# A change to a kernel

A Trainium2 kernel in Tile. Each change is traced through the code before it is run; then its result is given, and at the end why.

## The inputs

From the reference program:

~~~python
D_MODEL = 1024
BATCH = 1
SEQ = 2048
DEPTH = 1
MIX_WIDTH = D_MODEL
HEAD_DIM = 64
ATTN_WIDTH = MIX_WIDTH // 2
N_Q_HEADS = ATTN_WIDTH // HEAD_DIM
N_KV_HEADS = 2
KV_WIDTH = N_KV_HEADS * HEAD_DIM
TOK_WIDTH = MIX_WIDTH - ATTN_WIDTH
N_TOK_HEADS = TOK_WIDTH // HEAD_DIM
N_IN = ATTN_WIDTH + 2 * KV_WIDTH + 2 * TOK_WIDTH
CHUNK = 128
Q_BLOCK = 128
GRID_W = 64
ROPE_THETA = 10000.0
D_FF = 2816
CONV_W = 3
N_MOD = 6
EPS = 1e-6
kernel_name = "hybrid_attn_gmlp_convffn_encoder_layer"
_drawn_inputs = setup_inputs
def setup_inputs(seed: int = 0) -> dict:
    key = jax.random.key(seed)
    ks = jax.random.split(key, 24)
    f32 = jnp.float32
    L, D = DEPTH, D_MODEL
    def nrm(k, shape, scale):
        return jax.random.normal(k, shape, f32) * scale
    def gain(k, shape):
        return 1.0 + 0.05 * jax.random.normal(k, shape, f32)
    return {
        "x": nrm(ks[0], (BATCH, SEQ, D), 1.0),
        "c": nrm(ks[1], (BATCH, D), 1.0),
        "w_ada": nrm(ks[2], (L, D, N_MOD * D), 0.5 * D ** -0.5),
        "b_ada": nrm(ks[3], (L, N_MOD * D), 0.01),
        "g_norm1": gain(ks[4], (L, D)),
        "w_in": nrm(ks[5], (L, D, N_IN), D ** -0.5),
        "g_q": gain(ks[6], (L, HEAD_DIM)),
        "g_k": gain(ks[7], (L, HEAD_DIM)),
        "g_tok_v": gain(ks[8], (L, HEAD_DIM)),
        "w_s": nrm(ks[9], (L, N_TOK_HEADS, CHUNK, CHUNK), CHUNK ** -0.5),
        "b_s": 1.0 + nrm(ks[10], (L, N_TOK_HEADS, CHUNK), 0.01),
        "g_attn_out": gain(ks[11], (L, ATTN_WIDTH)),
        "g_tok_out": gain(ks[12], (L, TOK_WIDTH)),
        "w_out": nrm(ks[13], (L, MIX_WIDTH, D), MIX_WIDTH ** -0.5),
        "g_norm2": gain(ks[14], (L, D)),
        "w_up": nrm(ks[15], (L, D, 2 * D_FF), D ** -0.5),
        "w_conv": nrm(ks[16], (L, CONV_W, 2 * D_FF), CONV_W ** -0.5),
        "b_conv": nrm(ks[17], (L, 2 * D_FF), 0.01),
        "w_down": nrm(ks[18], (L, D_FF, D), D_FF ** -0.5),
        "g_final": gain(ks[19], (D,)),
    }
def setup_inputs(seed=0):
    import zlib
    import numpy as np
    out = dict(_drawn_inputs(seed))
    spreads = {}
    factors = {'b_ada': 3.893,
     'g_norm1': 4.34,
     'g_q': 8.0,
     'g_k': 8.0,
     'g_tok_v': 8.0,
     'b_s': 8.0,
     'g_attn_out': 5.425,
     'g_tok_out': 5.475,
     'g_norm2': 4.156,
     'b_conv': 8.0}
    for name, (base, spread) in spreads.items():
        noise = np.random.default_rng([zlib.crc32(name.encode()), seed]).standard_normal(out[name].shape)
        drawn = base * np.exp(spread * noise) if base else spread * noise
        out[name] = __import__('jax').numpy.asarray(drawn.astype(out[name].dtype))
    for name, factor in factors.items():
        out[name] = (out[name] * factor).astype(out[name].dtype)
    return out
~~~

## The kernel

This version passes the check below. Parts that the changes do not touch are left out, as marked.

~~~python
from contextlib import ExitStack
import concourse.bass as bass
import concourse.tile as tile
from concourse import mybir
from concourse.masks import make_identity
from concourse._compat import with_exitstack
F32 = mybir.dt.float32
F32R = mybir.dt.float32r
AF = mybir.ActivationFunctionType
ALU = mybir.AluOpType
AX = mybir.AxisListType
PSUM = bass.MemoryType.PSUM
DRAM = bass.MemoryType.DRAM
P = 128
S = 2048
D = 1024
NT = S // P
KT = D // P
NH = 8
NKV = 2
HD = 64
QB = 512
NB = S // QB
TPB = QB // P
HB = 256
NSB = S // HB
TPH = HB // P
QKV = 768
# ... lines 29 to 34 stand in the diff
SCALE = HD ** -0.5
V_C, V_BADA, V_G1, V_G2, V_GMIX, V_WCONV, V_BCONV, V_BS = 0, 8, 56, 64, 72, 80, 212, 256
NV = 264
R_GF, R_BG1, R_BG2, R_GQK, R_GV = 0, 1024, 2048, 3072, 3712
NR = 4224
@with_exitstack
def tile_encoder_layer(
    ctx: ExitStack,
    tc: tile.TileContext,
# ... lines 44 to 52 left out
    rope: bass.AP,
    out: bass.AP,
):
    nc = tc.nc
    const = ctx.enter_context(tc.tile_pool(name="const", bufs=1))
    dram = ctx.enter_context(tc.tile_pool(name="dram", bufs=1, space=DRAM))
    ident = const.tile([P, P], F32, name="ident")
    make_identity(nc, ident)
    ones = const.tile([P, P], F32, name="ones")
# ... lines 62 to 67 stand in the diff
    ql_d = [dram.tile([P, 4, QB], F32, name=f"ql_d{b}") for b in range(NB)]
    kh_d = dram.tile([P, S], F32, name="kh_d")
    kl_d = dram.tile([P, S], F32, name="kl_d")
    v_d = dram.tile([P, NT, NKV, 2 * HD], F32, name="v_d")
    gu_d = dram.tile([P, NT, 512], F32, name="gu_d")
    gv_d = dram.tile([P, NT, 512], F32, name="gv_d")
    tok_d = dram.tile([P, NT, 512], F32, name="tok_d")
    x2_d = dram.tile([P, NT, D], F32, name="x2_d")
    xn_d = [dram.tile([P, KT, HALF], F32, name=f"xn_d{h}") for h in range(NHALF)]
    g_d = dram.tile([NJ, P, S], F32, name="g_d")
    def rms_factor(pool, ss, n, width, name, bufs=None):
        r = pool.tile([P, n], F32, name=name, bufs=bufs)
        nc.gpsimd.tensor_scalar(out=r, in0=ss, scalar1=1.0 / width, scalar2=EPS, op0=ALU.mult, op1=ALU.add)
        nc.gpsimd.tensor_tensor(out=r, in0=r, in1=mhalf[:, 0:n], op=ALU.pow)
        return r
    def matmul3(ps, ah, al, bh, bl, first, last):
        nc.tensor.matmul(ps, lhsT=ah, rhs=bh, start=first, stop=False)
        nc.tensor.matmul(ps, lhsT=ah, rhs=bl, start=False, stop=False)
        nc.tensor.matmul(ps, lhsT=al, rhs=bh, start=False, stop=last)
    silu_c = const.tile([P, KT], F32, name="silu_c")
    nc.scalar.activation(out=silu_c, in_=vec[:, V_C:V_C + KT], func=AF.Silu)
    gate1_d = dram.tile([P, D], F32, name="gate1_d")
    gate2_d = dram.tile([P, D], F32, name="gate2_d")
    def ada_columns(lo, n, accs, wa_tile):
        w_ = n // len(accs)
        for kt in range(KT):
            w = wa_tile()
            nc.sync.dma_start(out=w[:, 0:n], in_=w_ada[kt * P:(kt + 1) * P, lo:lo + n])
            for c, acc in enumerate(accs):
                wc = w[:, c * w_:(c + 1) * w_]
                if kt == 0:
                    nc.vector.tensor_scalar(out=acc, in0=wc, scalar1=silu_c[:, 0:1], scalar2=None, op0=ALU.mult)
                else:
                    nc.vector.scalar_tensor_tensor(
                        out=acc, in0=wc, scalar=silu_c[:, kt:kt + 1], in1=acc, op0=ALU.mult, op1=ALU.add)
            yield
    def ada_to_partitions(ps, accs, lo, name):
        m, per = KT, KT // len(accs)
        for j in range(m):
            acc = accs[j // per]
            nc.tensor.matmul(ps[:, j:j + 1], lhsT=acc[:, (j % per) * P:(j % per + 1) * P], rhs=ones[:, 0:1],
                             start=True, stop=True)
        o = const.tile([P, m], F32, name=name)
        nc.vector.tensor_tensor(out=o, in0=ps[:, 0:m], in1=vec[:, V_BADA + lo // P:V_BADA + lo // P + m], op=ALU.add)
        return o
    def gains(mod_sc, g_at, name):
        o = const.tile([P, KT], F32, name=name)
        nc.vector.scalar_tensor_tensor(
            out=o, in0=mod_sc, scalar=1.0, in1=vec[:, g_at:g_at + KT], op0=ALU.add, op1=ALU.mult)
# ... lines 117 to 122 stand in the diff
    pps = p1.enter_context(tc.tile_pool(name="pps1", bufs=2, space=PSUM))
    def load_x(sb):
        xs = []
        for i in range(TPH):
            t = sb * TPH + i
            xt = wk.tile([P, D], F32, name="xt", tag="xt", bufs=4)
            nc.sync.dma_start(out=xt, in_=x[t * P:(t + 1) * P, :])
            xs.append(xt)
        return xs
    def wa_tile():
        return wk.tile([P, D], F32, name="wa", tag="xt", bufs=4)
    accs = [wk.tile([P, 512], F32, name=f"acc_c{c}", tag="qkA") for c in range(2)]
    for _ in ada_columns(D, D, accs, wa_tile):
# ... lines 136 to 139 left out
    for _ in ada_columns(0, D, accs, wa_tile):
        pass
    b1 = ada_to_partitions(pps.tile([P, 512], F32, name="ps_s1", tag="tp"), accs, 0, "b1")
    xs = load_x(0)
    wAh, wAl, wBh, wBl = [], [], [], []
    def split_weights(pool, kt, lo, n, tag, hs, ls):
        raw = wk.tile([P, D], F32, name=f"raw{tag}{kt}", tag="xt", bufs=4)
# ... lines 147 to 149 left out
        nc.scalar.copy(out=h, in_=raw[:, 0:n])
# ... lines 151 to 153 left out
    for kt in range(KT):
# ... lines 155 to 159 left out
    def norm_x(xs):
        ss = wk.tile([P, TPH], F32, name="ssx")
        for i in range(TPH):
            junk = wk.tile([P, D], mybir.dt.bfloat16, name="junk", tag="h32")
            nc.scalar.activation(out=junk, in_=xs[i], func=AF.Square, accum_out=ss[:, i:i + 1])
        r = rms_factor(wk, ss, TPH, D, "rx")
        for i in range(TPH):
            nc.vector.tensor_scalar(out=xs[i], in0=xs[i], scalar1=r[:, i:i + 1], scalar2=None, op0=ALU.mult)
    def h_pair(sb, xs, kp):
        tp = pps.tile([P, 2, HB], F32, name="tpx", tag="tp")
        h32 = wk.tile([P, 2, HB], F32, name="h32", tag="h32")
        for k in range(2):
            kt = 2 * kp + k
            for i in range(TPH):
                nc.tensor.transpose(out=tp[:, k, i * P:(i + 1) * P], in_=xs[i][:, kt * P:(kt + 1) * P], identity=ident)
            nc.scalar.activation(out=h32[:, k, :], in_=tp[:, k, :], func=AF.Identity, scale=s1[:, kt:kt + 1],
                                 bias=b1[:, kt:kt + 1])
        h = wk.tile([P, 2, HB], F32R, name=f"Hh{sb}_{kp}", tag="Hh", bufs=8)
        l = wk.tile([P, 2, HB], F32R, name=f"Hl{sb}_{kp}", tag="Hl", bufs=8)
        nc.scalar.copy(out=h, in_=h32)
        nc.vector.tensor_tensor(out=l, in0=h32, in1=h.bitcast(F32), op=ALU.subtract)
        return h, l
    def project(ps, H, i, wh, wl, lo, hi):
        tok = slice(i * P, (i + 1) * P)
        for kt in range(KT):
            h, l = H[kt // 2]
            matmul3(ps[:, lo:hi], h[:, kt % 2, tok], l[:, kt % 2, tok], wh[kt][:, lo:hi], wl[kt][:, lo:hi],
                    kt == 0, kt == KT - 1)
# ... lines 188 to 201 left out
        nc.scalar.copy(out=vt[:, :, HD:2 * HD], in_=vps)
# ... lines 203 to 218 left out
    def qk_transposes(t, qk):
        b, c = t // TPB, slice((t % TPB) * P, (t % TPB + 1) * P)
        tp = pps.tile([P, 512], F32, name="tpq", tag="tp")
# ... lines 222 to 226 left out
        nc.scalar.copy(out=qh, in_=tv)
# ... lines 228 to 230 left out
        tk = pps.tile([P, 512], F32, name="tpk", tag="tp")
# ... lines 232 to 234 left out
        nc.scalar.copy(out=kh, in_=tk[:, 0:P])
# ... lines 236 to 238 left out
    def z_post(t, ps):
        v = wk.tile([P, 512], F32, name="v")
        nc.scalar.activation(out=v, in_=ps[:, 512:1024], func=AF.Gelu_apprx_tanh)
        u = wk.tile([P, 512], F32, name="u")
        nc.scalar.activation(out=u, in_=ps[:, 0:512], func=AF.Gelu_apprx_tanh)
        nc.sync.dma_start(out=gu_d[:, t], in_=u)
        sq = wk.tile([P, 512], F32, name="sqv", tag="qkA")
        nc.scalar.activation(out=sq, in_=v, func=AF.Square)
        s8 = wk.tile([P, NH], F32, name="s8")
        nc.vector.tensor_reduce(out=s8, in_=sq.rearrange("p (h d) -> p h d", d=HD), axis=AX.X, op=ALU.add)
        r8 = rms_factor(wk, s8, NH, HD, "r8")
        v3 = v.rearrange("p (h d) -> p h d", d=HD)
# ... lines 251 to 308 stand in the diff
        nc.sync.dma_start(out=K1[i][HD:P, :].bitcast(F32), in_=kl_d[hd, :])
        nc.sync.dma_start(out=K2[i][0:HD, :].bitcast(F32), in_=kh_d[hd, :])
        nc.vector.tensor_scalar(
            out=K2[i][HD:HD + 1, :].rearrange("p (a q) -> p a q", q=P),
            in0=ones[HD:HD + 1, :].unsqueeze(1).broadcast_to([1, NT, P]),
            scalar1=-1.0, scalar2=None, op0=ALU.mult)
# ... lines 315 to 321 stand in the diff
            nc.sync.dma_start(out=ws_raw, in_=w_sT)
            wsh = ep.tile([P, NH, P], F32R, name="wsh", bufs=1)
            wsl = ep.tile([P, NH, P], F32R, name="wsl", bufs=1)
            nc.scalar.copy(out=wsh, in_=ws_raw)
            nc.vector.tensor_tensor(out=wsl, in0=ws_raw, in1=wsh.bitcast(F32), op=ALU.subtract)
            yield
            for sb in range(NSB):
                ts = slice(sb * TPH, (sb + 1) * TPH)
                v = ep.tile([P, TPH, 512], F32, name="ev")
# ... lines 331 to 338 left out
                for q in range(2):
                    tp = ps_m.tile([P, 4, TPH, HD], F32, name="tpe", tag="m")
# ... lines 341 to 344 left out
                    for k in range(4):
                        hd = 4 * q + k
                        hs = slice(hd * HD, (hd + 1) * HD)
                        nc.vector.scalar_tensor_tensor(
                            out=u[:, :, hs], in0=tp[:, k], scalar=vec[:, V_BS + hd:V_BS + hd + 1], in1=u[:, :, hs],
                            op0=ALU.add, op1=ALU.mult)
                    yield
                ss = ep.tile([P, TPH], F32, name="sst")
                for i in range(TPH):
                    junk = ep.tile([P, 512], mybir.dt.bfloat16, name="junkt", bufs=1)
# ... lines 355 to 387 stand in the diff
        wo = p2.enter_context(tc.tile_pool(name="wo", bufs=1))
        mods["gate1"] = wo.tile([P, D], F32, name="gate1")
        nc.sync.dma_start(out=mods["gate1"], in_=gate1_d)
        for kt in range(KT):
            raw = wk.tile([P, D], F32, name=f"rawo{kt}", tag="x2")
# ... lines 393 to 484 stand in the diff
            nc.tensor.transpose(out=tp[:, c * P:(c + 1) * P], in_=src[:, c * P:(c + 1) * P], identity=ident)
        h = wk.tile([P, 512], F32R, name="mh", bufs=2)
        l = wk.tile([P, 512], F32R, name="ml", bufs=2)
# ... lines 488 to 551 stand in the diff
            if prev is not None:
                next(prev, None)
            max_piece(n + 1, kt)
            due += steps / (7.0 * NT)
            while due >= 1.0:
                next(filler, None)
                due -= 1.0
        max_finish(n + 1)
        prev = cur
        if hq == NH - 1:
            for _ in filler:
# ... lines 563 to 601 stand in the diff
                y = wk.tile([P, HALF + 2], F32, name=f"y{ab}")
                cy = carry[:, ch, :]
                nc.scalar.activation(out=y[:, 1:HALF + 1], in_=z, func=AF.Identity, scale=w[1],
                                     bias=vec[:, V_BCONV + ch:V_BCONV + ch + 1])
                nc.vector.scalar_tensor_tensor(out=y[:, 2:HALF + 1], in0=z[:, 0:HALF - 1], scalar=w[0],
                                               in1=y[:, 2:HALF + 1], op0=ALU.mult, op1=ALU.add)
                if hf:
                    nc.gpsimd.tensor_tensor(out=y[:, 1:2], in0=y[:, 1:2], in1=cy[:, 1:2], op=ALU.add)
                    nc.gpsimd.tensor_scalar(out=y[:, 0:1], in0=cy[:, 0:1], scalar1=1.0, scalar2=None, op0=ALU.mult)
                    nc.vector.scalar_tensor_tensor(out=y[:, 0:HALF], in0=z, scalar=w[2],
                                                   in1=y[:, 0:HALF], op0=ALU.mult, op1=ALU.add)
                else:
                    nc.vector.scalar_tensor_tensor(out=y[:, 1:HALF], in0=z[:, 1:HALF], scalar=w[2],
                                                   in1=y[:, 1:HALF], op0=ALU.mult, op1=ALU.add)
                    nc.scalar.mul(cy[:, 1:2], z[:, HALF - 1:HALF], w[0])
                    nc.gpsimd.tensor_scalar(out=cy[:, 0:1], in0=y[:, HALF:HALF + 1], scalar1=1.0, scalar2=None,
                                            op0=ALU.mult)
                ys.append(y)
            lo, hi = (0, HALF + 1) if hf else (1, HALF)
            g = wk.tile([P, HALF + 2], F32, name="g")
            nc.scalar.activation(out=g[:, lo:hi], in_=ys[0][:, lo:hi], func=AF.Silu)
            nc.vector.tensor_tensor(out=g[:, lo:hi], in0=g[:, lo:hi], in1=ys[1][:, lo:hi], op=ALU.mult)
# ... lines 624 to 629 stand in the diff
    gate2 = wk.tile([P, D], F32, name="gate2", bufs=1)
    nc.sync.dma_start(out=gate2, in_=gate2_d)
    g_f = wk.tile([P, D], F32, name="g_f", bufs=1)
# ... lines 633 to 657 stand in the diff
            o = wk.tile([P, D], F32, name="o", bufs=3)
            for c in range(2):
                cs = slice(c * 512, (c + 1) * 512)
                nc.vector.tensor_tensor(out=o[:, cs], in0=ys[i][c], in1=gate2[:, cs], op=ALU.mult)
            nc.vector.tensor_tensor(out=o, in0=o, in1=x2, op=ALU.add)
            so = wk.tile([P, 1], F32, name="so")
            nc.scalar.activation(out=x2, in_=o, func=AF.Square, accum_out=so)
            ro = rms_factor(wk, so, 1, D, "ro")
# ... lines 666 to 668 left out
def _layout(inputs):
# ... lines 670 to 679 left out
    ], axis=1)
    b_ada = a["b_ada"][0]
    rows = np.concatenate([
# ... lines 683 to 688 left out
    ac = (pos % 64).astype(f32)[:, None] * inv[None, :]
    cos = np.concatenate([np.cos(ar), np.cos(ar), np.cos(ac), np.cos(ac)], axis=1)
    sin = np.concatenate([-np.sin(ar), np.sin(ar), -np.sin(ac), np.sin(ac)], axis=1)
    rope = np.stack([cos, sin]).astype(f32).reshape(2, NT, P, HD).transpose(2, 0, 1, 3)
# ... lines 693 to 699 left out
def _build(arrays):
    import concourse.bacc as bacc
    nc = bacc.Bacc("TRN2", target_bir_lowering=False, num_devices=1)
    args = [nc.dram_tensor(k, v.shape, mybir.dt.from_np(v.dtype), kind="ExternalInput").ap() for k, v in arrays.items()]
    args.append(nc.dram_tensor("out_0_dram", (S, D), F32, kind="ExternalOutput").ap())
# ... lines 705 to 713 left out
~~~

## The check

Each version is built for the chip and then run in the instruction-level simulator with its race detector on. The run must end, and the outputs must be finite and agree with the reference within bounds. A version can fail by a data race, a semaphore race, a deadlock, NaN or inf, wrong values, a read of memory that it has not written, or a refusal by the build. The simulator fills memory that was never written with NaN and refuses most reads of bytes that still belong to an earlier tile. Tile gives a tile its slot at its first write; tiles of one tag take their slots in the order in which the code first writes them, while other ready work may be reordered; a deadlock over slots is found when the kernel is built.

## Change 1, to the kernel above

~~~diff
--- before.py
+++ after.py
@@ -29,6 +29,7 @@
 NZ = 1024
 FF = 2816
 NJ = FF // P
+JT = 5
 HALF = 1024
 NHALF = S // HALF
 EPS = 1e-6
@@ -62,6 +63,12 @@
     nc.vector.memset(ones, 1.0)
     mhalf = const.tile([P, 16], F32, name="mhalf")
     nc.vector.memset(mhalf, -0.5)
+    fold = const.tile([P, HD], F32, name="fold")
+    nc.gpsimd.tensor_copy(out=fold[0:HD, :], in_=ident[0:HD, 0:HD])
+    nc.gpsimd.tensor_copy(out=fold[HD:P, :], in_=ident[HD:P, HD:P])
+    sum_cols = const.tile([P, HD + 2], F32R, name="sum_cols")
+    nc.vector.tensor_scalar(out=sum_cols[:, 0:HD], in0=ones[:, 0:HD], scalar1=0.0, scalar2=None, op0=ALU.mult)
+    nc.vector.tensor_copy(out=sum_cols[:, HD:HD + 2], in_=ones[:, 0:2])
     vec = const.tile([P, NV], F32, name="vec")
     nc.sync.dma_start(out=vec, in_=vecs)
     qh_d = [dram.tile([P, 4, QB], F32, name=f"qh_d{b}") for b in range(NB)]
@@ -117,6 +124,8 @@
         return o
     pr = ExitStack()
     wA = pr.enter_context(tc.tile_pool(name="wA", bufs=1, side="right"))
+    pm = ExitStack()
+    ps_m = pm.enter_context(tc.tile_pool(name="ps_m", bufs=2, space=PSUM, side="right"))
     p1 = ExitStack()
     wB = p1.enter_context(tc.tile_pool(name="wB", bufs=1))
     wk = p1.enter_context(tc.tile_pool(name="wk1", bufs=2))
@@ -251,58 +260,86 @@
         nc.vector.tensor_tensor(out=v3, in0=v3, in1=r8.unsqueeze(2).broadcast_to([P, NH, HD]), op=ALU.mult)
         nc.gpsimd.tensor_tensor(out=v, in0=v, in1=g_v, op=ALU.mult)
         nc.sync.dma_start(out=gv_d[:, t], in_=v)
+    mods = {k: const.tile([P, KT], F32, name=f"mod_{k}") for k in ("b2", "c2")}
+    def ada_background():
+        for dst, lo, r_at in (("gate1", 2 * D, R_BG1), ("b2", 3 * D, None), ("c2", 4 * D, None)):
+            for half in range(2):
+                cl = lo + half * 512
+                acc = wk.tile([P, 512], F32, name="bacc", bufs=1)
+                def wa():
+                    return wk.tile([P, 512], F32, name="bwa", bufs=1)
+                yield from ada_columns(cl, 512, [acc], wa)
+                ps = pps.tile([P, 512], F32, name="psb", tag="tp")
+                if r_at is not None:
+                    g = wa()
+                    nc.sync.dma_start(out=g, in_=rows[r_at + half * 512:r_at + (half + 1) * 512].partition_broadcast(P))
+                    nc.tensor.matmul(ps, lhsT=ones, rhs=acc, start=True, stop=True)
+                    nc.vector.tensor_tensor(out=g, in0=ps, in1=g, op=ALU.add)
+                    nc.sync.dma_start(out=gate1_d[:, half * 512:(half + 1) * 512], in_=g)
+                else:
+                    for j in range(4):
+                        nc.tensor.matmul(ps[:, j:j + 1], lhsT=acc[:, j * P:(j + 1) * P], rhs=ones[:, 0:1],
+                                         start=True, stop=True)
+                    at = V_BADA + cl // P
+                    nc.vector.tensor_tensor(out=mods[dst][:, half * 4:half * 4 + 4], in0=ps[:, 0:4],
+                                            in1=vec[:, at:at + 4], op=ALU.add)
+                yield
+        mods["s2"] = gains(mods["c2"], V_G2, "s2")
+    background = ada_background()
+    ready = []
+    ropes = {}
+    def qkv_tile(t, H):
+        sb, i = divmod(t, TPH)
+        if i == 0:
+            ropes[sb] = wk.tile([P, 2, TPH, HD], F32, name="rope_sb")
+            nc.sync.dma_start(out=ropes[sb], in_=rope[:, :, sb * TPH:(sb + 1) * TPH, :])
+        ps = pps.tile([P, 1024], F32, name="psA", tag="big")
+        project(ps, H, i, wAh, wAl, 0, 512)
+        project(ps, H, i, wAh, wAl, 512, QKV)
+        if ready:
+            qk_transposes(*ready.pop())
+        ready.append((t, qkv_post(t, ps, ropes[sb])))
+        next(background, None)
+        next(background, None)
+    def z_tile(t, H):
+        ps = pps.tile([P, 1024], F32, name="psB", tag="big")
+        project(ps, H, t % TPH, wBh, wBl, 512, 1024)
+        if ready:
+            qk_transposes(*ready.pop())
+        project(ps, H, t % TPH, wBh, wBl, 0, 512)
+        z_post(t, ps)
+        next(background, None)
+        next(background, None)
     norm_x(xs)
     H = [h_pair(0, xs, kp) for kp in range(KT // 2)]
     xs = load_x(1)
     for kt in range(KT):
         split_weights(wB, kt, QKV, NZ, "wB", wBh, wBl)
-    ready = []
-    for sb in range(NSB):
-        rope_sb = wk.tile([P, 2, TPH, HD], F32, name="rope_sb")
-        nc.sync.dma_start(out=rope_sb, in_=rope[:, :, sb * TPH:(sb + 1) * TPH, :])
-        more = sb + 1 < NSB
+    for sb in range(NSB - 2):
         Hn = []
+        norm_x(xs)
         for i in range(TPH):
-            t = sb * TPH + i
-            if i == 0 and more:
-                norm_x(xs)
-            ps = pps.tile([P, 1024], F32, name="psA", tag="big")
-            project(ps, H, i, wAh, wAl, 0, 512)
-            project(ps, H, i, wAh, wAl, 512, QKV)
-            if more:
-                Hn.append(h_pair(sb + 1, xs, i))
-            ready.append((t, qkv_post(t, ps, rope_sb)))
-        if not more:
-            pr.close()
+            qkv_tile(sb * TPH + i, H)
+            Hn.append(h_pair(sb + 1, xs, i))
         for i in range(TPH):
-            t = sb * TPH + i
-            ps = pps.tile([P, 1024], F32, name="psB", tag="big")
-            project(ps, H, i, wBh, wBl, 512, 1024)
-            qk_transposes(*ready.pop(0))
-            project(ps, H, i, wBh, wBl, 0, 512)
-            if more:
-                Hn.append(h_pair(sb + 1, xs, 2 + i))
-            z_post(t, ps)
-        if sb + 2 < NSB:
-            xs = load_x(sb + 2)
+            z_tile(sb * TPH + i, H)
+            Hn.append(h_pair(sb + 1, xs, 2 + i))
+        xs = load_x(sb + 2)
         H = Hn
-    p1.close()
-    p2 = ExitStack()
-    kv = p2.enter_context(tc.tile_pool(name="kv", bufs=1, side="right"))
-    wk = p2.enter_context(tc.tile_pool(name="wk2", bufs=2))
-    ps_s = p2.enter_context(tc.tile_pool(name="ps_s", bufs=4, space=PSUM))
-    ps_o = p2.enter_context(tc.tile_pool(name="ps_o", bufs=1, space=PSUM))
-    ps_m = p2.enter_context(tc.tile_pool(name="ps_m", bufs=2, space=PSUM))
-    fold = const.tile([P, HD], F32, name="fold")
-    nc.gpsimd.tensor_copy(out=fold[0:HD, :], in_=ident[0:HD, 0:HD])
-    nc.gpsimd.tensor_copy(out=fold[HD:P, :], in_=ident[HD:P, HD:P])
+    Hn = []
+    norm_x(xs)
+    for i in range(TPH):
+        qkv_tile((NSB - 2) * TPH + i, H)
+        Hn += [h_pair(NSB - 1, xs, 2 * i + k) for k in range(2)]
+    for i in range(TPH):
+        qkv_tile((NSB - 1) * TPH + i, Hn)
+    pr.close()
+    pk = ExitStack()
+    kv = pk.enter_context(tc.tile_pool(name="kv", bufs=1, side="right"))
     VW = 2 * HD + 2
     K1 = [kv.tile([P, S], F32R, name=f"K1_{i}") for i in range(NKV)]
     K2 = [kv.tile([HD + 1, S], F32R, name=f"K2_{i}") for i in range(NKV)]
-    V = [(kv, wk)[i].tile([P, NT, VW], F32R, name=f"V{i}", bufs=1) for i in range(NKV)]
-    maxcol = [wk.tile([P, TPB, HD + 1], F32, name=f"maxcol{i}", bufs=1) for i in range(2)]
-    for i in range(2):
-        nc.gpsimd.memset(maxcol[i], 0.0)
+    V = [kv.tile([P, NT, VW], F32R, name="V0"), None]
     def load_kv(i):
         hd = slice(i * HD, (i + 1) * HD)
         nc.sync.dma_start(out=K1[i][0:HD, :].bitcast(F32), in_=kh_d[hd, :])
@@ -315,7 +352,121 @@
         nc.sync.dma_start(out=V[i][:, :, 0:2 * HD].bitcast(F32), in_=v_d[:, :, i, :])
         nc.vector.tensor_copy(out=V[i][:, :, 2 * HD:VW],
                               in_=ones[:, 0:2 * NT].rearrange("p (t c) -> p t c", c=2))
-    mods = {}
+    units = [(b, hq) for b in range(NB) for hq in range(NH)]
+    NU = len(units)
+    X1, X2, mx, attn = {}, {}, {}, {}
+    def load_q(n):
+        if n >= NU:
+            return
+        b, hq = units[n]
+        rows_ = slice((hq % 2) * HD, (hq % 2 + 1) * HD)
+        pool = kv if n % 3 < 2 else at
+        X1[n] = pool.tile([P, QB], F32R, name=f"X1_{n}", tag=f"X1_{n % 3}", bufs=1)
+        X2[n] = pool.tile([HD + 1, QB], F32R, name=f"X2_{n}", tag=f"X2_{n % 3}", bufs=1)
+        nc.sync.dma_start(out=X1[n][0:HD, :].bitcast(F32), in_=qh_d[b][rows_, hq // 2, :])
+        nc.sync.dma_start(out=X1[n][HD:P, :].bitcast(F32), in_=qh_d[b][rows_, hq // 2, :])
+        nc.sync.dma_start(out=X2[n][0:HD, :].bitcast(F32), in_=ql_d[b][rows_, hq // 2, :])
+    def max_piece(n, p, pool=None, tag="s"):
+        if n >= NU:
+            return
+        i = units[n][1] // 4
+        a, c = divmod(p, 4)
+        if p == 0:
+            mx[n] = kv.tile([P, TPB, 4], F32, name="mx", bufs=2)
+        s = (pool or ps_s).tile([P, 512], F32, name="sp", tag=tag)
+        nc.tensor.matmul(s, lhsT=X1[n][:, a * P:(a + 1) * P], rhs=K1[i][:, c * 512:(c + 1) * 512], start=True, stop=True)
+        nc.vector.tensor_reduce(out=mx[n][:, a, c:c + 1], in_=s, axis=AX.X, op=ALU.max)
+    load_kv(0)
+    load_q(0)
+    load_q(1)
+    for k in range(4):
+        z_tile((NSB - 2) * TPH + k, (H, Hn)[k // TPH])
+        if k >= 2:
+            for p in range(8 * (k - 2), 8 * (k - 1)):
+                max_piece(0, p, ps_m, "m")
+    for _ in background:
+        pass
+    p1.close()
+    pat = ExitStack()
+    at = pat.enter_context(tc.tile_pool(name="at", bufs=2, side="right"))
+    p2 = ExitStack()
+    wk = p2.enter_context(tc.tile_pool(name="wk2", bufs=2))
+    ps_s = pat.enter_context(tc.tile_pool(name="ps_s", bufs=4, space=PSUM))
+    ps_o = pat.enter_context(tc.tile_pool(name="ps_o", bufs=1, space=PSUM))
+    V[1] = at.tile([P, NT, VW], F32R, name="V1", bufs=1)
+    maxcol = [at.tile([P, TPB, HD + 1], F32, name=f"maxcol{i}", bufs=1) for i in range(2)]
+    for i in range(2):
+        nc.gpsimd.memset(maxcol[i], 0.0)
+    def max_finish(n):
+        if n >= NU:
+            return
+        mc = maxcol[n % 2]
+        nc.vector.tensor_reduce(out=mc[:, :, HD], in_=mx[n], axis=AX.X, op=ALU.max)
+        tp = ps_m.tile([P, 512], F32, name="tpm1", tag="m")
+        for a in range(TPB):
+            nc.tensor.transpose(out=tp[0:HD + 1, a * P:(a + 1) * P], in_=mc[:, a, :], identity=ident)
+        nc.scalar.copy(out=X2[n][HD:HD + 1, :], in_=tp[HD:HD + 1, :])
+    def attend(n):
+        b, hq = units[n]
+        i = hq // 4
+        if hq == 0:
+            attn[b] = [wk.tile([P, 512], F32, name=f"attn{b}_{a}", tag="attn", bufs=6) for a in range(TPB)]
+        pool_pl = (1, 5, 9, 13) if b == 0 else (3, 11)
+        sum_pe = tuple(range(0, NT, 2)) if b == 0 else ()
+        sum_pool = [kt for kt in range(NT) if kt not in sum_pe]
+        o1 = ps_o.tile([P, 512], F32, name="o1")
+        o2 = ps_o.tile([P, 512], F32, name="o2")
+        acc = at.tile([P, 512], F32, name="acc")
+        pend = []
+        def values(kt, ph, pl):
+            first = kt == 0
+            nc.tensor.matmul(o1, lhsT=V[i][:, kt, 0:2 * HD], rhs=ph, start=first, stop=kt == NT - 1)
+            if kt in sum_pe:
+                nc.tensor.matmul(o2[0:HD + 2, :], lhsT=sum_cols, rhs=ph, start=first, stop=False)
+                first = False
+            nc.tensor.matmul(o2[0:HD + 2, :], lhsT=V[i][:, kt, HD:VW], rhs=pl, start=first, stop=kt == NT - 1)
+        for kt in range(NT):
+            kc = slice(kt * P, (kt + 1) * P)
+            s = ps_s.tile([P, 512], F32, name="st", tag="s")
+            nc.tensor.matmul(s, lhsT=K1[i][:, kc], rhs=X1[n], start=True, stop=False)
+            nc.tensor.matmul(s, lhsT=K2[i][:, kc], rhs=X2[n], start=False, stop=True)
+            ph = at.tile([P, 512], F32R, name="ph", bufs=4)
+            pl = at.tile([P, 512], F32R, name="pl", bufs=3)
+            if kt in pool_pl:
+                p = at.tile([P, 512], F32, name="p32", bufs=1)
+                nc.scalar.activation(out=p, in_=s, func=AF.Exp, scale=SCALE)
+                nc.scalar.copy(out=ph, in_=p)
+                nc.gpsimd.tensor_tensor(out=pl, in0=p, in1=ph.bitcast(F32), op=ALU.subtract)
+            else:
+                nc.scalar.activation(out=s, in_=s, func=AF.Exp, scale=SCALE)
+                nc.scalar.copy(out=ph, in_=s)
+                nc.vector.tensor_tensor(out=pl, in0=s, in1=ph.bitcast(F32), op=ALU.subtract)
+            if kt == sum_pool[0]:
+                nc.gpsimd.tensor_scalar(out=acc, in0=ph.bitcast(F32), scalar1=1.0, scalar2=None, op0=ALU.mult)
+            elif kt in sum_pool:
+                nc.gpsimd.tensor_tensor(out=acc, in0=acc, in1=ph.bitcast(F32), op=ALU.add)
+            pend.append((kt, ph, pl))
+            if len(pend) > 2:
+                values(*pend.pop(0))
+            yield
+        for v in pend:
+            values(*v)
+        os_ = at.tile([P, 512], F32, name="os")
+        nc.scalar.copy(out=os_, in_=o1)
+        nc.vector.tensor_tensor(out=os_[0:HD, :], in0=o2[0:HD, :], in1=os_[0:HD, :], op=ALU.add)
+        nc.vector.tensor_tensor(out=acc[HD:HD + 1, :], in0=o2[HD:HD + 1, :], in1=acc[HD:HD + 1, :], op=ALU.add)
+        yield
+        yield
+        of = ps_m.tile([P, TPB, P], F32, name="of", tag="m")
+        for a in range(TPB):
+            ac = slice(a * P, (a + 1) * P)
+            nc.tensor.matmul(of[:, a, 0:HD], lhsT=os_[:, ac], rhs=fold, start=True, stop=True)
+            nc.tensor.matmul(of[:, a, HD:HD + 1], lhsT=acc[:, ac], rhs=ones[:, 0:1], start=True, stop=True)
+        ri = at.tile([P, TPB], F32, name="ri")
+        nc.vector.reciprocal(out=ri, in_=of[:, :, HD])
+        for a in range(TPB):
+            nc.vector.tensor_scalar(out=attn[b][a][:, hq * HD:(hq + 1) * HD], in0=of[:, a, 0:HD],
+                                    scalar1=ri[:, a:a + 1], scalar2=None, op0=ALU.mult)
     def early():
         with tc.tile_pool(name="early", bufs=2) as ep:
             ws_raw = ep.tile([P, NH, P], F32, name="ws_raw", tag="wa", bufs=3)
@@ -355,33 +506,9 @@
                     nc.scalar.activation(out=junk, in_=u[:, i, :], func=AF.Square, accum_out=ss[:, i:i + 1])
                 r = rms_factor(ep, ss, TPH, 512, "rt")
                 for i in range(TPH):
-                    nc.vector.tensor_scalar(out=u[:, i, :], in0=u[:, i, :], scalar1=r[:, i:i + 1], scalar2=None,
-                                            op0=ALU.mult)
+                    nc.scalar.mul(u[:, i, :], u[:, i, :], r[:, i:i + 1])
                 nc.sync.dma_start(out=tok_d[:, ts], in_=u)
                 yield
-            def wa():
-                return ep.tile([P, D], F32, name="wa", tag="wa", bufs=3)
-            def gate(lo, r_at):
-                acc = ep.tile([P, D], F32, name="acc", tag="acc", bufs=1)
-                yield from ada_columns(lo, D, [acc], wa)
-                g = ep.tile([P, D], F32, name="gate", tag="gate", bufs=1)
-                nc.sync.dma_start(out=g, in_=rows[r_at:r_at + D].partition_broadcast(P))
-                for c in range(2):
-                    cs = slice(c * 512, (c + 1) * 512)
-                    ps = ps_m.tile([P, 512], F32, name="psg", tag="m")
-                    nc.tensor.matmul(ps, lhsT=ones, rhs=acc[:, cs], start=True, stop=True)
-                    nc.vector.tensor_tensor(out=g[:, cs], in0=ps, in1=g[:, cs], op=ALU.add)
-                mods[lo] = g
-            yield from gate(2 * D, R_BG1)
-            nc.sync.dma_start(out=gate1_d, in_=mods[2 * D])
-            for key, lo in (("b2", 3 * D), ("c2", 4 * D)):
-                acc = ep.tile([P, D], F32, name="acc", tag="acc", bufs=1)
-                yield from ada_columns(lo, D, [acc], wa)
-                mods[key] = ada_to_partitions(ps_m.tile([P, 512], F32, name="psb", tag="m"), [acc], lo, key)
-            mods["s2"] = gains(mods["c2"], V_G2, "s2")
-            yield from gate(5 * D, R_BG2)
-            nc.sync.dma_start(out=gate2_d, in_=mods[5 * D])
-            yield
         yield from load_wout()
     wOh, wOl = [], []
     def load_wout():
@@ -393,92 +520,12 @@
             nc.sync.dma_start(out=raw, in_=w_out[kt * P:(kt + 1) * P, :])
             h = wo.tile([P, D], F32R, name=f"wOh{kt}")
             l = wo.tile([P, D], F32R, name=f"wOl{kt}")
-            nc.vector.tensor_scalar(out=raw, in0=raw, scalar1=vec[:, V_GMIX + kt:V_GMIX + kt + 1], scalar2=None,
-                                    op0=ALU.mult)
+            nc.scalar.mul(raw, raw, vec[:, V_GMIX + kt:V_GMIX + kt + 1])
             nc.scalar.copy(out=h, in_=raw)
             nc.vector.tensor_tensor(out=l, in0=raw, in1=h.bitcast(F32), op=ALU.subtract)
             wOh.append(h)
             wOl.append(l)
             yield
-    units = [(b, hq) for b in range(NB) for hq in range(NH)]
-    NU = len(units)
-    X1, X2, mx, attn = {}, {}, {}, {}
-    def load_q(n):
-        if n >= NU:
-            return
-        b, hq = units[n]
-        if hq == 0:
-            attn[b] = wk.tile([P, TPB, 512], F32, name="attn")
-        rows_ = slice((hq % 2) * HD, (hq % 2 + 1) * HD)
-        X1[n] = wk.tile([P, QB], F32R, name="X1", bufs=3)
-        X2[n] = wk.tile([HD + 1, QB], F32R, name="X2", bufs=3)
-        nc.sync.dma_start(out=X1[n][0:HD, :].bitcast(F32), in_=qh_d[b][rows_, hq // 2, :])
-        nc.sync.dma_start(out=X1[n][HD:P, :].bitcast(F32), in_=qh_d[b][rows_, hq // 2, :])
-        nc.sync.dma_start(out=X2[n][0:HD, :].bitcast(F32), in_=ql_d[b][rows_, hq // 2, :])
-    def max_piece(n, p):
-        if n >= NU:
-            return
-        i = units[n][1] // 4
-        a, c = divmod(p, 4)
-        if p == 0:
-            mx[n] = wk.tile([P, TPB, 4], F32, name="mx")
-        s = ps_s.tile([P, 512], F32, name="sp", tag="s")
-        nc.tensor.matmul(s, lhsT=X1[n][:, a * P:(a + 1) * P], rhs=K1[i][:, c * 512:(c + 1) * 512], start=True, stop=True)
-        nc.vector.tensor_reduce(out=mx[n][:, a, c:c + 1], in_=s, axis=AX.X, op=ALU.max)
-    def max_finish(n):
-        if n >= NU:
-            return
-        mc = maxcol[n % 2]
-        nc.vector.tensor_reduce(out=mc[:, :, HD], in_=mx[n], axis=AX.X, op=ALU.max)
-        tp = ps_m.tile([P, 512], F32, name="tpm1", tag="m")
-        for a in range(TPB):
-            nc.tensor.transpose(out=tp[0:HD + 1, a * P:(a + 1) * P], in_=mc[:, a, :], identity=ident)
-        nc.scalar.copy(out=X2[n][HD:HD + 1, :], in_=tp[HD:HD + 1, :])
-    def attend(n):
-        b, hq = units[n]
-        i = hq // 4
-        o1 = ps_o.tile([P, 512], F32, name="o1")
-        o2 = ps_o.tile([P, 512], F32, name="o2")
-        acc = wk.tile([P, 512], F32, name="acc")
-        pend = []
-        def values(kt, ph, pl):
-            nc.tensor.matmul(o1, lhsT=V[i][:, kt, 0:2 * HD], rhs=ph, start=kt == 0, stop=kt == NT - 1)
-            nc.tensor.matmul(o2[0:HD + 2, :], lhsT=V[i][:, kt, HD:VW], rhs=pl, start=kt == 0, stop=kt == NT - 1)
-        for kt in range(NT):
-            kc = slice(kt * P, (kt + 1) * P)
-            s = ps_s.tile([P, 512], F32, name="st", tag="s")
-            nc.tensor.matmul(s, lhsT=K1[i][:, kc], rhs=X1[n], start=True, stop=False)
-            nc.tensor.matmul(s, lhsT=K2[i][:, kc], rhs=X2[n], start=False, stop=True)
-            nc.scalar.activation(out=s, in_=s, func=AF.Exp, scale=SCALE)
-            ph = wk.tile([P, 512], F32R, name="ph", bufs=4)
-            pl = wk.tile([P, 512], F32R, name="pl", bufs=3)
-            nc.scalar.copy(out=ph, in_=s)
-            nc.vector.tensor_tensor(out=pl, in0=s, in1=ph.bitcast(F32), op=ALU.subtract)
-            if kt == 0:
-                nc.gpsimd.tensor_scalar(out=acc, in0=ph.bitcast(F32), scalar1=1.0, scalar2=None, op0=ALU.mult)
-            else:
-                nc.gpsimd.tensor_tensor(out=acc, in0=acc, in1=ph.bitcast(F32), op=ALU.add)
-            pend.append((kt, ph, pl))
-            if len(pend) > 2:
-                values(*pend.pop(0))
-            yield
-        for v in pend:
-            values(*v)
-        os_ = wk.tile([P, 512], F32, name="os")
-        nc.scalar.copy(out=os_, in_=o1)
-        nc.vector.tensor_tensor(out=os_[0:HD, :], in0=o2[0:HD, :], in1=os_[0:HD, :], op=ALU.add)
-        nc.vector.tensor_tensor(out=acc[HD:HD + 1, :], in0=o2[HD:HD + 1, :], in1=acc[HD:HD + 1, :], op=ALU.add)
-        yield
-        yield
-        of = ps_m.tile([P, TPB, P], F32, name="of", tag="m")
-        for a in range(TPB):
-            ac = slice(a * P, (a + 1) * P)
-            nc.tensor.matmul(of[:, a, 0:HD], lhsT=os_[:, ac], rhs=fold, start=True, stop=True)
-            nc.tensor.matmul(of[:, a, HD:HD + 1], lhsT=acc[:, ac], rhs=ones[:, 0:1], start=True, stop=True)
-        ri = wk.tile([P, TPB], F32, name="ri")
-        nc.vector.reciprocal(out=ri, in_=of[:, :, HD])
-        nc.vector.tensor_tensor(out=attn[b][:, :, hq * HD:(hq + 1) * HD], in0=of[:, :, 0:HD],
-                                in1=ri.unsqueeze(2).broadcast_to([P, TPB, HD]), op=ALU.mult)
     def mixed_T(src):
         tp = ps_m.tile([P, 512], F32, name="tpm2", tag="m")
         for c in range(4):
@@ -488,64 +535,73 @@
         nc.scalar.copy(out=h, in_=tp)
         nc.vector.tensor_tensor(out=l, in0=tp, in1=h.bitcast(F32), op=ALU.subtract)
         return h, l
-    def out_proj(b):
-        for i in range(TPB):
-            t = b * TPB + i
-            at = attn[b][:, i, :]
-            tk = wk.tile([P, 512], F32, name="tk")
-            nc.sync.dma_start(out=tk, in_=tok_d[:, t])
+    def out_proj(b, acc_pool, acc_tag):
+        t0 = b * TPB
+        def prep(i):
+            tk = wk.tile([P, 512], F32, name="tk", bufs=1)
+            nc.sync.dma_start(out=tk, in_=tok_d[:, t0 + i])
+            a_ = attn[b][i]
+            sa = wk.tile([P, 1], F32, name="sa")
+            junk = wk.tile([P, D], mybir.dt.bfloat16, name="junk2", bufs=1)
+            nc.scalar.activation(out=junk[:, 0:512], in_=a_, func=AF.Square, accum_out=sa)
+            ra = rms_factor(wk, sa, 1, 512, "ra")
+            nc.vector.tensor_scalar(out=a_, in0=a_, scalar1=ra, scalar2=None, op0=ALU.mult)
+            m0 = mixed_T(tk)
+            yield
+            m1 = mixed_T(a_)
+            yield
+            return m0, m1
+        def half(mt, x2, c):
+            cs = slice(c * 512, (c + 1) * 512)
+            po = acc_pool.tile([P, 512], F32, name="po", tag=acc_tag)
+            for n, kt in enumerate([4, 5, 6, 7, 0, 1, 2, 3]):
+                h, l = mt[0] if kt >= 4 else mt[1]
+                ks = slice((kt % 4) * P, (kt % 4 + 1) * P)
+                matmul3(po, h[:, ks], l[:, ks], wOh[kt][:, cs], wOl[kt][:, cs], n == 0, n == KT - 1)
+                yield
+            nc.vector.tensor_tensor(out=x2[:, cs], in0=po, in1=mods["gate1"][:, cs], op=ALU.mult)
+        def residual(t, x2):
             xt = wk.tile([P, D], F32, name="x3", bufs=1)
             nc.sync.dma_start(out=xt, in_=x[t * P:(t + 1) * P, :])
-            sa = wk.tile([P, 1], F32, name="sa")
-            junk = wk.tile([P, D], mybir.dt.bfloat16, name="junk2", bufs=1)
-            nc.scalar.activation(out=junk[:, 0:512], in_=at, func=AF.Square, accum_out=sa)
-            ra = rms_factor(wk, sa, 1, 512, "ra")
-            nc.vector.tensor_scalar(out=at, in0=at, scalar1=ra, scalar2=None, op0=ALU.mult)
-            mt = [mixed_T(tk)]
-            yield
-            mt.append(mixed_T(at))
-            yield
-            x2 = wk.tile([P, D], F32, name="x2")
-            for c in range(2):
-                cs = slice(c * 512, (c + 1) * 512)
-                po = ps_m.tile([P, 512], F32, name="po", tag="m")
-                for n, kt in enumerate([4, 5, 6, 7, 0, 1, 2, 3]):
-                    h, l = mt[0] if kt >= 4 else mt[1]
-                    ks = slice((kt % 4) * P, (kt % 4 + 1) * P)
-                    matmul3(po, h[:, ks], l[:, ks], wOh[kt][:, cs], wOl[kt][:, cs], n == 0, n == KT - 1)
-                    yield
-                nc.vector.tensor_tensor(out=x2[:, cs], in0=po, in1=mods["gate1"][:, cs], op=ALU.mult)
             nc.gpsimd.tensor_tensor(out=x2, in0=x2, in1=xt, op=ALU.add)
             nc.sync.dma_start(out=x2_d[:, t], in_=x2)
             sx = wk.tile([P, 1], F32, name="sx")
+            junk = wk.tile([P, D], mybir.dt.bfloat16, name="junk2", bufs=1)
             nc.scalar.activation(out=junk, in_=x2, func=AF.Square, accum_out=sx)
             rx = rms_factor(wk, sx, 1, D, "rx2")
             nc.vector.tensor_scalar(out=x2, in0=x2, scalar1=rx, scalar2=None, op0=ALU.mult)
-            yield
+        def post(t, x2):
+            hf, tt = divmod(t, HALF // P)
             for c in range(2):
                 tp = ps_m.tile([P, 512], F32, name="tpx2", tag="m")
                 for k in range(4):
                     kt = 4 * c + k
                     nc.tensor.transpose(out=tp[:, k * P:(k + 1) * P], in_=x2[:, kt * P:(kt + 1) * P], identity=ident)
-                xe = wk.tile([P, 4, P], F32, name="xe")
+                xe = wk.tile([P, 4, P], F32, name="xe", bufs=1)
                 nc.scalar.copy(out=xe.rearrange("p k q -> p (k q)"), in_=tp)
-                hf, tt = divmod(t, HALF // P)
                 nc.sync.dma_start(out=xn_d[hf][:, 4 * c:4 * c + 4, tt * P:(tt + 1) * P], in_=xe)
                 yield
-    load_kv(0)
-    load_q(0)
-    load_q(1)
-    for p in range(16):
-        max_piece(0, p)
+        mt = yield from prep(0)
+        last = None
+        for i in range(TPB):
+            x2 = wk.tile([P, D], F32, name="x2")
+            yield from half(mt, x2, 0)
+            if last:
+                yield from post(*last)
+            nxt = (yield from prep(i + 1)) if i + 1 < TPB else None
+            yield from half(mt, x2, 1)
+            residual(t0 + i, x2)
+            last, mt = (t0 + i, x2), nxt
+        yield from post(*last)
     max_finish(0)
     load_kv(1)
-    steps = 4 * 21
+    steps = 4 * 20
     filler, due = early(), 0.0
     prev = None
     for n, (b, hq) in enumerate(units):
         load_q(n + 2)
         if b > 0 and hq == 1:
-            filler, due = out_proj(b - 1), 0.0
+            filler, due = out_proj(b - 1, ps_m, "m"), 0.0
         cur = attend(n)
         for kt in range(NT):
             next(cur, None)
@@ -563,39 +619,62 @@
                 pass
     for _ in prev:
         pass
-    for _ in out_proj(NB - 1):
+    pat.close()
+    pk.close()
+    p3 = ExitStack()
+    w3 = p3.enter_context(tc.tile_pool(name="w3", bufs=2, side="right"))
+    h3a = p3.enter_context(tc.tile_pool(name="h3a", bufs=4, side="right"))
+    ps_z = p3.enter_context(tc.tile_pool(name="ps_z", bufs=2, space=PSUM))
+    ptail = ExitStack()
+    ps_x = ptail.enter_context(tc.tile_pool(name="ps_x", bufs=2, space=PSUM))
+    for _ in out_proj(NB - 1, ps_x, "x"):
         pass
+    ptail.close()
     p2.close()
-    p3 = ExitStack()
     wk = p3.enter_context(tc.tile_pool(name="wk3", bufs=2))
-    ps_z = p3.enter_context(tc.tile_pool(name="ps_z", bufs=2, space=PSUM))
     carry = const.tile([P, 2 * NJ, 2], F32, name="carry")
+    def ada_gate2():
+        for half in range(2):
+            acc = wk.tile([P, 512], F32, name="acc3", bufs=1)
+            def wa():
+                return wk.tile([P, 512], F32, name="wa3")
+            yield from ada_columns(5 * D + half * 512, 512, [acc], wa)
+            g = wa()
+            nc.sync.dma_start(out=g, in_=rows[R_BG2 + half * 512:R_BG2 + (half + 1) * 512].partition_broadcast(P))
+            ps = ps_m.tile([P, 512], F32, name="psg", tag="m")
+            nc.tensor.matmul(ps, lhsT=ones, rhs=acc, start=True, stop=True)
+            nc.vector.tensor_tensor(out=g, in0=ps, in1=g, op=ALU.add)
+            nc.sync.dma_start(out=gate2_d[:, half * 512:(half + 1) * 512], in_=g)
+            yield
+    background = ada_gate2()
+    orders = (tuple(range(KT)), (4, 5, 6, 7, 0, 1, 2, 3))
     for hf in range(NHALF):
-        Hh, Hl = [], []
-        for kt in range(KT):
-            raw = wk.tile([P, HALF], F32, name="hraw")
+        Hh, Hl = [None] * KT, [None] * KT
+        for kt in orders[hf]:
+            raw = h3a.tile([P, HALF], F32, name="hraw", bufs=2)
             nc.sync.dma_start(out=raw, in_=xn_d[hf][:, kt, :])
-            nc.scalar.activation(out=raw, in_=raw, func=AF.Identity, scale=mods["s2"][:, kt:kt + 1], bias=mods["b2"][:, kt:kt + 1])
-            h = wk.tile([P, HALF], F32R, name="H3h", bufs=KT + 1)
-            l = wk.tile([P, HALF], F32R, name="H3l", bufs=KT + 1)
-            nc.vector.tensor_copy(out=h, in_=raw)
-            nc.gpsimd.tensor_tensor(out=l, in0=raw, in1=h.bitcast(F32), op=ALU.subtract)
-            Hh.append(h)
-            Hl.append(l)
+            nc.scalar.activation(out=raw, in_=raw, func=AF.Identity, scale=mods["s2"][:, kt:kt + 1],
+                                 bias=mods["b2"][:, kt:kt + 1])
+            pool, part, nb = (h3a, "a", 4) if kt < 4 else (wk, "b", 8)
+            Hh[kt] = pool.tile([P, HALF], F32R, name=f"H3h{hf}_{kt}", tag="H3h" + part, bufs=nb)
+            Hl[kt] = pool.tile([P, HALF], F32R, name=f"H3l{hf}_{kt}", tag="H3l" + part, bufs=nb)
+            nc.vector.tensor_copy(out=Hh[kt], in_=raw)
+            nc.vector.tensor_tensor(out=Hl[kt], in0=raw, in1=Hh[kt].bitcast(F32), op=ALU.subtract)
         for j in range(NJ):
-            raw = wk.tile([P, KT, 2, P], F32, name="wuraw")
+            raw = w3.tile([P, KT, 2, P], F32, name="wuraw")
             nc.sync.dma_start(out=raw, in_=w_up[j])
-            wh = wk.tile([P, KT, 2, P], F32R, name="wuh")
-            wl = wk.tile([P, KT, 2, P], F32R, name="wul")
+            wh = w3.tile([P, KT, 2, P], F32R, name="wuh")
+            wl = w3.tile([P, KT, 2, P], F32R, name="wul")
             nc.scalar.copy(out=wh, in_=raw)
             nc.gpsimd.tensor_tensor(out=wl, in0=raw, in1=wh.bitcast(F32), op=ALU.subtract)
+            next(background, None)
             ys = []
             for ab in range(2):
                 ch = ab * NJ + j
                 w = [vec[:, V_WCONV + tap * 2 * NJ + ch:V_WCONV + tap * 2 * NJ + ch + 1] for tap in range(3)]
-                z = ps_z.tile([P, HALF], F32, name=f"z{ab}")
-                for kt in range(KT):
-                    for a, bb, first, last in ((wh, Hh, kt == 0, False), (wh, Hl, False, False), (wl, Hh, False, kt == KT - 1)):
+                z = ps_z.tile([P, HALF], F32, name="z")
+                for n, kt in enumerate(orders[hf]):
+                    for a, bb, first, last in ((wh, Hh, n == 0, False), (wh, Hl, False, False), (wl, Hh, False, n == KT - 1)):
                         for c in range(HALF // 512):
                             nc.tensor.matmul(z[:, c * 512:(c + 1) * 512], lhsT=a[:, kt, ab, :],
                                              rhs=bb[kt][:, c * 512:(c + 1) * 512], start=first, stop=last)
@@ -624,6 +703,7 @@
             t0 = hf * HALF - 1 + lo
             nc.sync.dma_start(out=g_d[j, :, t0:t0 + hi - lo], in_=g[:, lo:hi])
     p3.close()
+    pm.close()
     p4 = ExitStack()
     wk = p4.enter_context(tc.tile_pool(name="wk4", bufs=2))
     ps_y = p4.enter_context(tc.tile_pool(name="ps_y", bufs=1, space=PSUM))
@@ -633,25 +713,33 @@
     nc.sync.dma_start(out=g_f, in_=rows[R_GF:R_GF + D].partition_broadcast(P))
     for b in range(NB):
         ys = [[ps_y.tile([P, 512], F32, name=f"y{i}_{c}") for c in range(2)] for i in range(TPB)]
+        ops = []
+        def products(i, j):
+            gh, gl, wh, wl = ops[j]
+            ts = slice(i * P, (i + 1) * P)
+            for a, w, first, last in ((gh, wh, j == 0, False), (gh, wl, False, False), (gl, wh, False, j == NJ - 1)):
+                for c in range(2):
+                    nc.tensor.matmul(ys[i][c], lhsT=a[:, ts], rhs=w[:, c * 512:(c + 1) * 512], start=first, stop=last)
         for j in range(NJ):
             graw = wk.tile([P, QB], F32, name="graw", bufs=4)
             nc.sync.dma_start(out=graw, in_=g_d[j, :, b * QB:(b + 1) * QB])
-            gh = wk.tile([P, QB], F32R, name="gh", bufs=4)
-            gl = wk.tile([P, QB], F32R, name="gl", bufs=4)
+            gh = wk.tile([P, QB], F32R, name="gh", bufs=8)
+            gl = wk.tile([P, QB], F32R, name="gl", bufs=8)
             nc.vector.tensor_copy(out=gh, in_=graw)
             nc.vector.tensor_tensor(out=gl, in0=graw, in1=gh.bitcast(F32), op=ALU.subtract)
             wraw = wk.tile([P, D], F32, name="wdraw", bufs=4)
             nc.sync.dma_start(out=wraw, in_=w_down[j * P:(j + 1) * P, :])
-            wh = wk.tile([P, D], F32R, name="wdh", bufs=4)
-            wl = wk.tile([P, D], F32R, name="wdl", bufs=4)
+            wh = wk.tile([P, D], F32R, name="wdh", bufs=8)
+            wl = wk.tile([P, D], F32R, name="wdl", bufs=8)
             nc.scalar.copy(out=wh, in_=wraw)
             nc.gpsimd.tensor_tensor(out=wl, in0=wraw, in1=wh.bitcast(F32), op=ALU.subtract)
-            for i in range(TPB):
-                ts = slice(i * P, (i + 1) * P)
-                for a, w, first, last in ((gh, wh, j == 0, False), (gh, wl, False, False), (gl, wh, False, j == NJ - 1)):
-                    for c in range(2):
-                        nc.tensor.matmul(ys[i][c], lhsT=a[:, ts], rhs=w[:, c * 512:(c + 1) * 512], start=first, stop=last)
+            ops.append((gh, gl, wh, wl))
+            if j < NJ - JT:
+                for i in range(TPB):
+                    products(i, j)
         for i in range(TPB):
+            for j in range(NJ - JT, NJ):
+                products(i, j)
             t = b * TPB + i
             x2 = wk.tile([P, D], F32, name="x2f", bufs=4)
             nc.sync.dma_start(out=x2, in_=x2_d[:, t])
~~~

### Trace

1. Hunks, in order.
 - `JT = 5`.
 - `fold` moves up to const; new `sum_cols` [P,66] F32R.
 - `ps_m` (2 PSUM banks, tag "m", right side) now opens before phase 1.
 - `ada_background` (tags bacc, bwa, psb on "tp") replaces the gate1/b2/c2 part of `early`.
 - `qkv_tile`/`z_tile` use a `ready` list. The last two token pairs run all QKV first, then `pr.close()`, `kv`, `load_kv(0)`, then four `z_tile`s with unit 0's maxima on tag "m".
 - `load_q`, `max_piece` and `attend` move up; `attend` gets `sum_pe`, `pool_pl` and per-row attn tiles (6 slots).
 - `early` loses its gates.
 - `out_proj` becomes prep/half/residual/post, with the next `prep` between the two halves.
 - Phase 3 has `w3`, `h3a`, `ps_z` z×2, `ps_x`, `ada_gate2` and kt orders; phase 4 holds back the last JT products.

2. PSUM banks. Phase 1: "tp" 2×1, "big" 2×2, "m" 2, sum 8. Attention: "s" 4, o1 1, o2 1, "m" 2, sum 8. Phase 3: z 2×2, "x" 2, "m" 2, sum 8. Phase 4 follows `pm.close()` with eight 1-bank tiles. All fit.

3. `sum_cols`: VectorE writes columns 0..63 as 0 and 64..65 as 1. In `values`, block 0, kt=0: the sum_cols matmul carries start, then `first = False`, so the pl product accumulates into the same 66 rows of o2. At kt=15 only the pl product runs, with stop. For b>0, `sum_pe` is empty and pl starts. Each group has exactly one start over its bank, as the Trainium skill's PSUM page requires.

4. `pool_pl` branch: GpSimd reads `p` and `ph`, both SBUF; the PSUM tile is read by ScalarE alone. Legal, since of the two only GpSimd is barred from PSUM.

5. `ada_background` count: six halves, each 8 yields from `ada_columns` plus one, 54. Calls: 24 tiles in the loop ×2 = 48, then four `qkv_tile`s ×2 = 8, total 56. `mods["s2"]` is therefore set, and `for _ in background` drains anything left. bwa has one slot, but each `wa()` follows the last read of its predecessor.

6. Hh/Hl slots: 8 each, four per token pair. At the end H (pair 6) and Hn (pair 7) hold 8; pair 5's last reader, the `z_tile` of t=11, is written before pair 7's first write. Holds.

7. `ready` at the tail. `qkv_tile(14)` pops 13 and appends 14; `qkv_tile(15)` pops 14 and appends 15. Nothing pops 15 before `load_kv(0)`. That call issues `dma_start(out=K2[i][0:HD, :].bitcast(F32), in_=kh_d[hd, :])` over all 2048 columns. The `kh` of tile 15 is first made in `qk_transposes(15)` by `nc.scalar.copy(out=kh, in_=tk[:, 0:P])`, and that call comes in the first `z_tile` (t=12), after `load_kv(0)`. The line that stores kh is left out, but no store of it can precede its making. Columns 1920..2047 of kh_d (and of kl_d) are therefore read before anything writes them: a run-time fault.

8. `out_proj` slots. `mixed_T` takes `h = wk.tile([P, 512], F32R, name="mh", bufs=2)`, and ml likewise. `mt = yield from prep(0)` holds m0 and m1, which fills both slots of mh and both of ml. For i=0: `half(mt, x2, 0)`, no post, then `nxt = (yield from prep(i + 1))`, and only after that `half(mt, x2, 1)`. Does `prep(1)` find an mh slot? Its first mixed_T needs old m0's slot. A slot frees after all accessors of its tile, and the matmuls of `half(mt, x2, 1)` with kt 4..7 read old m0. So the copy into the new h waits for half 1.

9. Can half 1 go ahead of it? For b−1 = 0 the call is `out_proj(b - 1, ps_m, "m")`, so its `po` is a tag "m" tile, and that tag has 2 slots. In code order the tag's first writes are: tpm2 of tk (prep 1), tpm2 of a_ (prep 1), then po of half 1, with attention's tpm1 and `of` interleaved. The first tpm2 is released only once `nc.scalar.copy(out=h, in_=tp)` and the ml subtract have read it, and both need the mh/ml slots held by old m0. The second tpm2 needs old m1's slots, also read by half 1. Both "m" slots are thus held by tiles that cannot drain, and po cannot overtake them, since a tag is first written in code order.

10. The cycle: po waits for a tpm2 slot; tpm2 waits for its copy into mh; mh waits for old m0's release; old m0 waits for the half-1 matmuls, which write po. Does any interleaved attention tile help? tpm1 and `of` only occupy "m" slots too, so they add to the queue. The earlier code built both mixed tiles, ran both halves, and only then began the next tile, so mh was released before its reuse. Nothing in the new code closes the cycle.

11. The last block calls `out_proj(NB - 1, ps_x, "x")`. There po has its own tag, so half 1 can run ahead and release mh. Only the blocks under ps_m are stuck, and block 0, i=0, is reached first.

12. x2 in `out_proj`: two slots, `last` and current; `post(*last)` is written before the third x2. attn: 6 slots, 4 live per block. Block 1's four tiles are first written in attention unit 8 onward, and two of them need old rows freed by `prep`, which adds pressure on the same generator without releasing it.

13. Phase 3: H3 "a" has 4 slots and "b" 8, and `orders[1]` starts with 4..7, which take fresh b slots. Phase 4: gh, gl, wdh and wdl have 8 slots; the last five j are held for the tail, while those of j<17 are read in their own trip. Both close.

14. Space: the kv tiles exceed wA's 49152 bytes only slightly, and the wk1 tiles of the unprinted lines prevent a full sum; no verdict rests on it.

15. Ranking. The slot cycle of steps 8 to 10 holds on every schedule and is met when the kernel is built. The read of unwritten kh_d in step 7 is just as certain, but it needs a run. The forecast is a deadlock over the mh/ml and "m" slots in `out_proj`, found by the build.

Verdict before the run: it deadlocks (chance of passing: 3 in 100).

### Result

The version deadlocked.

~~~text
DeadlockException: Deadlock detected!
Tile x3_7574 (needed by I-7575, InstDMACopy from kernel.py::565) is waiting for a slot of tag 'x3' (without tag= or offset=, a tile's tag is its name) of pool 'wk2' (bufs=1); all of that tag's slots are held by x3_7002.
Tile X1_13_7056 (needed by I-7058, InstDMACopy from kernel.py::366) is waiting for a slot of tag 'X1_1' of pool 'kv' (bufs=1); all of that tag's slots are held by X1_10_6142.
Tile X2_13_7057 (needed by I-7060, InstDMACopy from kernel.py::368) is waiting for a slot of tag 'X2_1' of pool 'kv' (bufs=1); all of that tag's slots are held by X2_10_6143.
Tile X1_14_7386 (needed by I-7388, InstDMACopy from kernel.py::366) is waiting for a slot of tag 'X1_2' of pool 'at' (bufs=1); all of that tag's slots are held by X1_11_6408.
Tile X2_14_7387 (needed by I-7390, InstDMACopy from kernel.py::368) is waiting for a slot of tag 'X2_2' of pool 'at' (bufs=1); all of that tag's slots are held by X2_11_6409.
Tile attn1_3_6150 (needed by I-6492, InstTensorScalarPtr from kernel.py::468) is waiting for a slot of tag 'attn' of pool 'wk2' (bufs=6); all of that tag's slots are held by attn0_1_3569, attn0_2_3570, attn0_3_3571, attn1_0_6147, attn1_1_6148, attn1_2_6149.
Tile mh_6730 (needed by I-6732, InstTensorCopy from kernel.py::535) is waiting for a slot of tag 'mh' (without tag= or offset=, a tile's tag is its name) of pool 'wk2' (bufs=2); all of that tag's slots are held by mh_6463, mh_6501.
Tile tpm1_6735 (needed by I-6736, InstMatmult from kernel.py::407) is waiting for a slot of tag 'm' of pool 'ps_m' (bufs=2); all of that tag's slots are held by of_6478, tpm2_6725.
Tile X1_15_7694 (needed by I-7696, InstDMACopy from kernel.py::366) is waiting for a slot of tag 'X1_0' of pool 'kv' (bufs=1); all of that tag's slots are held by X1_12_6741.
Tile X2_15_7695 (needed by I-7698, InstDMACopy from kernel.py::368) is waiting for a slot of tag 'X2_0' of pool 'kv' (bufs=1); all of that tag's slots are held by X2_12_6742.
[cut]
~~~

## Trying a fix

Steps 8 to 10 found it: mh_6730 waits for mh_6463 and mh_6501, while tpm2_6725 and of_6478 hold both "m" slots. A third mh and ml slot breaks the cycle. Step 7's unread `ready` entry needs its flush before `load_kv(0)`. The message is cut.

~~~diff
--- before.py
+++ after.py
@@ -334,4 +334,5 @@
     for i in range(TPH):
         qkv_tile((NSB - 1) * TPH + i, Hn)
+    qk_transposes(*ready.pop())
     pr.close()
     pk = ExitStack()
@@ -531,6 +532,6 @@
         for c in range(4):
             nc.tensor.transpose(out=tp[:, c * P:(c + 1) * P], in_=src[:, c * P:(c + 1) * P], identity=ident)
-        h = wk.tile([P, 512], F32R, name="mh", bufs=2)
-        l = wk.tile([P, 512], F32R, name="ml", bufs=2)
+        h = wk.tile([P, 512], F32R, name="mh", bufs=3)
+        l = wk.tile([P, 512], F32R, name="ml", bufs=3)
         nc.scalar.copy(out=h, in_=tp)
         nc.vector.tensor_tensor(out=l, in0=tp, in1=h.bitcast(F32), op=ALU.subtract)
~~~

The third slot drains the next tk transpose. The a_ transposes then free attn0_1, so of_6478 drains and po gets an "m" slot; half 1's first four kt release the old pair for the fourth. Three slots add 4096 bytes to wk2, where four would add 8192. The flush stores keys of tile 15 before their load. Unprinted pools are the main risk. Chance of passing: 82 in 100.

The patched version passed the check.

The run confirms that three `mh` and `ml` slots and the early flush together pass, though not on a chip. The patch cures the slot cycle and keeps the new pipeline. It gives up 4096 bytes and the place of tile 15's transposes between the first `z_tile`'s projections; loading after that `z_tile` would keep it by the printed order. The flush was not tested alone.

## Why change 1 failed

The rule comes from the given condition that tiles of one tag are first written in code order, and from step 8: a slot frees after all accessors of its tile. The earlier kernel was protected by finishing both halves before the next `mixed_T`, and by a whole-block `attn` tile with two slots.

The early load falls under a second rule: a load is ordered only after stores written before it in the code. The earlier kernel called `load_kv(0)` after the whole projection loop, which popped every `ready` entry.

On a chip. The build stops while the instructions are being ordered, so no program exists and nothing reaches a chip.

The trace in hindsight. The cause was reached; steps 8 to 10 decided it.

Step 9 is false in "Both "m" slots are thus held by tiles that cannot drain", meaning two tpm2 tiles. The message shows one tpm2 tile beside an `of` tile; the second tpm2 never got a slot.

Step 10 is false in saying that tpm1 and `of` "only occupy "m" slots too". The `of` tile is a link of the cycle: its normalisation waits for an `attn` slot that `prep(1)` would free. Step 12 left this at "adds pressure". Step 10's last sentence, that nothing in the new code "closes the cycle", is false as worded: the new order of `prep(1)` before half 1 closes it, and nothing opens it.

Recounted and right: 54 yields against the 56 calls made before the last four `z_tile`s (those add 8, which step 5's total leaves out), 8 banks, 17 direct trips, 49152 bytes.

Step 7's early read of kh_d follows from the printed order. The build stopped before it could run, and the patched version does not have it, so no run shows it. The patched version passes with the last block under `ps_x`, but no run tests step 11's claim about that block with two slots.

To carry over. When a software pipeline moves the next stage's preparation ahead of the current stage's last reader, count the slots of every tag that both hold at once. Then follow the shared PSUM tag in code order, including other generators' tiles whose readers wait on the same stage. When deferred steps are popped from a list, check before each load that every entry whose stores the load covers has been popped.
